# A change to a kernel

A Trainium2 kernel in raw Bass. Each change is traced through the code before it is run; then its result is given, and at the end why.

## The inputs

From the reference program:

~~~python
D_MODEL = 1024
BATCH = 1
SEQ = 1024
DEPTH = 2
GRID_W = 64
CTX_LEN = 256
MIX_WIDTH = D_MODEL
F_GROUPS = 4
F_CH = MIX_WIDTH // 2 // F_GROUPS
F_WIDTH = F_GROUPS * F_CH
H_DIFF = 4
DH = MIX_WIDTH // 2 // H_DIFF // 2
DV = 2 * DH
QK_WIDTH = H_DIFF * 2 * DH
ATT_WIDTH = H_DIFF * DV
F0 = 0
Q0 = F0 + F_WIDTH
K0 = Q0 + QK_WIDTH
V0 = K0 + QK_WIDTH
G0 = V0 + ATT_WIDTH
EVEN_IN = G0 + MIX_WIDTH
CONV_WIDTH = MIX_WIDTH
CONV_K = 3
ODD_IN = 4 * CONV_WIDTH
N_EVEN = (DEPTH + 1) // 2
N_ODD = DEPTH // 2
ROPE_BASE = 10000.0
Q_BLOCK = 128
EPS = 1e-6
ATTN_SCALE = DH ** -0.5
DEPTH_2 = 1
D_RG = D_MODEL
RG_BLOCK_W = 256
RG_BLOCKS = D_RG // RG_BLOCK_W
CONV_W = 4
RG_C = 8.0
HG_EXPAND = 128
HG_HEADS = D_MODEL // HG_EXPAND
HG_DK = HG_EXPAND
HG_DV = D_MODEL // HG_HEADS
HG_CHUNK = 32
F_MIN = 1e-30
D_FF = 4 * D_MODEL
NORM_EPS = 1e-6
SPLIT_SIZES = (D_RG, D_RG, HG_HEADS * HG_DK, HG_HEADS * HG_DK, HG_HEADS * HG_DV, HG_HEADS * HG_DV, D_MODEL, D_MODEL)
def setup_inputs(seed=0):
    out = dict(first_inputs(seed))
    for name, value in second_inputs(seed + 1).items():
        if name != "x":
            out[name + "_2"] = value
    return out
def setup_inputs(seed=0):
    import zlib
    import numpy as np
    out = dict(_drawn_inputs(seed))
    spreads = {}
    factors = {'even_q_norm': 8.0,
     'even_k_norm': 8.0,
     'even_lambda_q1': 8.0,
     'even_lambda_q2': 3.228,
     'even_subln': 6.681,
     'norm_mix_2': 7.257,
     'b_r_2': 45.131,
     'b_i_2': 35.306,
     'hg_norm_2': 24.88,
     'norm_mlp_2': 18.59,
     'norm_final_2': 7.419,
     'conv_b_2': 6.322}
    for name, (base, spread) in spreads.items():
        noise = np.random.default_rng([zlib.crc32(name.encode()), seed]).standard_normal(out[name].shape)
        drawn = base * np.exp(spread * noise) if base else spread * noise
        out[name] = __import__('jax').numpy.asarray(drawn.astype(out[name].dtype))
    for name, factor in factors.items():
        out[name] = (out[name] * factor).astype(out[name].dtype)
    return out
~~~

## The kernel

This version passes the check below. Parts that the changes do not touch are left out, as marked.

~~~python
import concourse.bass as bass
from concourse import mybir
import numpy as np
F32 = mybir.dt.float32
F32R = mybir.dt.float32r
I32 = mybir.dt.int32
ALU = mybir.AluOpType
ACT = mybir.ActivationFunctionType
AX = mybir.AxisListType
P = 128
D = 1024
N = 1024
NC = 256
NK = NC + N
KT = D // P
NT = N // P
GRID_W = 64
GROUPS = 4
HEADS = 4
DH = 64
# ... lines 21 to 24 left out
SCALE = DH ** -0.5
# ... lines 26 to 36 left out
    at, out = 0, {}
# ... lines 38 to 51 left out
def shape_tables():
    ident = np.eye(P, dtype=np.float32)
    ones = np.ones((P, P), np.float32)
    blocks = np.kron(np.eye(2), np.ones((64, 64))).astype(np.float32)
    basic = np.concatenate([ident, ones, blocks], axis=1)
# ... lines 57 to 65 left out
    half = DH // 2
    freqs = (np.float32(10000.0) ** (-np.arange(0, half, 2, dtype=np.float32) / np.float32(half))).astype(np.float32)
    d = np.arange(P) % DH
# ... lines 69 to 73 left out
    for lev in range(LEVELS):
        L = 1 << lev
        t = [x for x in range(P) if (x // L) % 2 == 1]
        for j, tt in enumerate(t):
# ... lines 78 to 83 left out
def build(nc, I, out_dram):
    names = {}
    def sem(name):
        if name not in names:
            names[name] = nc.alloc_semaphore(name)
        return names[name]
    base = 16512
    def at(name, offset, shape, dt=F32):
        return nc.alloc_sbuf_tensor_at(name, [P] + list(shape), dt, offset=base + offset)
    KB = 1024
# ... lines 94 to 100 left out
    ident, ones, blocks = basic[:, 0:P], basic[:, P:2 * P], basic[:, 2 * P:3 * P]
    identb = ident.rearrange("p (a t) -> p a t", a=1).to_broadcast([P, 8, P])
# ... lines 103 to 117 left out
    NLAM = Dv[:, 57:58]
# ... lines 119 to 121 left out
    x0 = y0 + 32 * KB
    t0 = x0 + 32 * KB
    Y = at("Y", y0, [KT, N])
    X = at("X", x0, [KT, N])
# ... lines 126 to 141 left out
    uf = at("uf", x0, [2, N])
    fa = at("fa", x0 + 8 * KB, [2, 2, 2, P])
    fb = at("fb", x0 + 12 * KB, [2, 2, 2, P])
    Zf = at("Zf", x0 + 16 * KB, [2, 4, 2, 2, P])
    tok = at("tok", x0 + 32 * KB, [2, 2, 4, 256])
    chan = at("chan", t0 + 34 * KB, [2 * P])
    qT = at("qT", x0, [HEADS, N])
    kT = at("kT", x0 + 16 * KB, [HEADS, NK])
    vT = at("vT", x0 + 36 * KB, [10, 4 * P])
    s0 = x0 + 56 * KB
    qsq = at("qsq", s0, [NK])
    qR = at("qR", s0 + 5 * KB, [NK])
    rope = at("rope", y0 + 16 * KB, [2, N])
    qz = at("qz", y0 + 24 * KB, [N])
# ... lines 156 to 172 stand in the diff
    sg = at("sg", t0 + 13 * KB, [N])
    cv2 = at("cv2", t0 + 17 * KB, [N])
    xp = at("xp", t0, [N + 3])
    xc = at("xc", t0 + 5 * KB, [2, N])
    xch = at("xch", t0 + 13 * KB, [2, N], F32R)
    mixg = at("mixg", t0 + 13 * KB, [2, N])
    xcl = at("xcl", t0 + 21 * KB, [2, N], F32R)
    gel = at("gel", t0 + 29 * KB, [2, N])
    ra = at("ra", t0 + 37 * KB, [2, N])
    ru = at("ru", t0 + 45 * KB, [N])
# ... lines 183 to 196 left out
    mk = [at(f"mk{lev}", off, [64], I32) for lev, off in enumerate(
# ... lines 198 to 203 left out
    PS = nc.alloc_psum_tensor("PS", [P, 4096], F32)
    def acc(s):
        return PS[:, s * 1024:(s + 1) * 1024]
    def bank(b, n=512, off=0):
        return PS[:, b * 512 + off:b * 512 + off + n]
# ... lines 209 to 237 left out
    def sp_program(sp):
        def unit_from(u, slot, dst, src):
            need = sp.snap(u + 1)
# ... lines 241 to 246 left out
        def units(phase, n_iter, cols, m):
            n = len(cols)
            with sp.Fori(1, n_iter + 1) as i:
                for j, (off, step) in enumerate(cols):
                    col = sp.snap(i * step + (off - step))
                    unit_from(i * n + (BASE[phase] + j - n), j % 2, Wraw[:, j % 2, :, :], m[:, :, bass.ds(col, P)])
# ... lines 253 to 255 left out
        for h in range(2):
            c = slice(h * 512, h * 512 + 512)
            for j in range(4):
                sp.dma_start(X[:, 2 * j:2 * j + 2, c], xk[:, 2 * j:2 * j + 2, c]).then_inc(sem(f"x_loaded{h}{j}"), 16)
# ... lines 260 to 283 left out
        with sp.Fori(0, 4) as i:
            for j, off in enumerate([0, 128, 1024, 1152, None, None, 6144, 6272]):
                u = i * 8 + (BASE["rg"] + j)
                if off is None:
                    blk = sp.snap(i * 1)
                    m = (w_r, w_i)[j - 4]
                    unit_from(u, j % 2, Wraw[:, j % 2, 0:4, :].rearrange("p (k m) c -> p k (m c)", k=2),
                              m[:, bass.ds(blk, 1), :, :].rearrange("p b k m -> p (b k) m"))
                else:
                    col = sp.snap(i * 256 + off)
                    unit_from(u, j % 2, Wraw[:, j % 2, :, :], w_in2[:, :, bass.ds(col, P)])
        with sp.Fori(0, 4) as i:
            for j in range(10):
                col = sp.snap(i * 256 + ((2048, 3072, 4096, 5120, 7168)[j % 5] + 128 * (j // 5)))
                unit_from(i * 10 + (BASE["hg"] + j), j % 2, Wraw[:, j % 2, :, :], w_in2[:, :, bass.ds(col, P)])
        units("ho", 4, [(0, 256), (128, 256)], squares["ho"])
        with sp.Fori(0, 4) as c:
            for j in range(8):
                col = sp.snap(c * 1024 + j * 128)
                unit_from(c * 16 + (BASE["mlp"] + j), j % 2, Wraw[:, j % 2, :, :], w_up[:, :, bass.ds(col, P)])
            for j in range(8):
                chunk = sp.snap(c * 1)
                unit_from(c * 16 + (BASE["mlp"] + 8 + j), j % 2, Wraw[:, j % 2, :, :],
                          w_down[:, bass.ds(chunk, 1), :, j * P:(j + 1) * P].rearrange("p c k m -> p (c k) m"))
        orow = out_dram.rearrange("b (t p) d -> p (b t) d", p=P)
        for t in range(NT):
            sp.wait_ge(sem("os_ready"), t + 1)
            sp.dma_start(orow[:, t, :], os_[:, t % 2, :]).then_inc(sem(f"stored{t % 2}"), 16)
        sp.wait_ge(sem("stored0"), 16 * (NT // 2))
        sp.wait_ge(sem("stored1"), 16 * (NT // 2))
    def pool_program(pool):
        def split(u, slot, tiles=KT):
            pool.wait_ge(hi_ready, u + 1)
            pool.tensor_tensor(Wlo[:, slot, 0:tiles, :], Wraw[:, slot, 0:tiles, :],
                               Whi[:, slot, 0:tiles, :].bitcast(F32), ALU.subtract).then_inc(lo_ready, 1)
        def splits(a, b):
            with pool.Fori(0, (b - a) // 2) as i:
                for s in range(2):
                    split(i * 2 + (a + s), (a + s) % 2)
# ... lines 323 to 344 stand in the diff
                split(i * 8 + (BASE["rg"] + j), j % 2, 4 if j in (4, 5) else KT)
        splits(BASE["hg"], UNITS)
    gate = lambda l: 24 * l + 16
    COPY, IDN, SQRT, SQUARE = ACT.Copy, ACT.Identity, ACT.Sqrt, ACT.Square
    def act_program(act):
        def split(u, slot, load, tiles=KT):
            act.wait_ge(w_loaded[slot], load)
            act.wait_ge(acc_ready, u + 1)
            act.activation(Whi[:, slot, 0:tiles, :], Wraw[:, slot, 0:tiles, :], COPY).then_inc(hi_ready, 1)
        def split_next(i, n, b, tiles=KT):
# ... lines 355 to 357 left out
        def norm(tag, src, n, tiles_hi, shift, b0, squares=True):
            for k in range(KT if squares else 0):
                act.wait_ge(sem("sq_free"), KT * NORM[tag] + k + 1)
                act.activation(sq[:, k % 2, 0:n], src[:, k, 0:n], SQUARE).then_inc(sem("sq_ready"), 1)
            act.wait_ge(sem("sq_free"), KT * (NORM[tag] + 1) + 2)
            act.activation(Rn[:, 0:n], bank(b0, n), SQRT, bias=EPSC, scale=1.0 / D).then_inc(sem("rms_root"), 1)
            if tiles_hi is None:
                return
            for k in range(KT):
                act.wait_ge(sem("scaled"), KT * NORM[tag] + k + 1)
                act.activation(tiles_hi[:, k, 0:n], tn[:, k % 2, 0:n], IDN, bias=shift(k)).then_inc(sem("norm_hi"), 1)
        def square(i, n, b, k, s, tag):
            evacuated(act, i, n, b)
            act.wait_ge(sem("sq_free"), k + (KT * NORM[tag] + 1))
            act.activation((sq2 if tag == "n4" else sq)[:, s, :], X[:, k, :], SQUARE).then_inc(sem("sq_ready"), 1)
        def split_y(tag):
            for k in range(KT):
                act.activation(Hh[:, k, :], Y[:, k, :], COPY).then_inc(sem("y_hi"), 1)
# ... lines 376 to 380 left out
        act.activation(small[:, 0:8], small[:, 0:8], ACT.Exp).then_inc(sem("lb_exp"), 1)
        act.wait_ge(sem("lam_abs"), 1)
        act.activation(small[:, 32:40], small[:, 24:32], ACT.Exp, scale=-1.0).then_inc(sem("lam_exp"), 1)
        act.wait_ge(sem("lamsum"), 1)
        act.activation(small[:, 8:10], bank(0, 2), ACT.Exp).then_inc(sem("lamexp"), 1)
        for h in range(2):
            for k in range(KT):
# ... lines 388 to 391 left out
                act.activation(xsq[:, n % 4, :], X[:, k, h * 512:h * 512 + 512], SQUARE).then_inc(sem("xsq_ready"), 1)
            act.wait_ge(sem("xsq_read"), KT * (h + 1))
            act.activation(Rx[:, h * 512:h * 512 + 512], bank(4 + h), SQRT, bias=EPSC, scale=1.0 / D).then_inc(sem("x_root"), 1)
# ... lines 395 to 397 left out
        for k in range(KT):
# ... lines 399 to 402 left out
            act.activation(tnx[:, k % 2, :], X[:, k, :], IDN, scale=A0[:, k:k + 1], bias=M[:, k, 0:1])
            act.drain()
            act.activation(Hh[:, k, :], tnx[:, k % 2, :], COPY).then_inc(sem("x_hi"), 1)
# ... lines 406 to 414 left out
        def context_root():
            act.wait_ge(sem("csq_read"), KT)
            act.activation(Rc[:, :], bank(6, NC), SQRT, bias=EPSC, scale=1.0 / D).then_inc(sem("c_root"), 1)
            act.dma_start(tok[:, :, :, :, :].rearrange("p h c a n -> p (h c a n)"), nW["token_dft"]).then_inc(sem("tok_loaded"), 16)
        def context_modulate():
            for k in range(KT):
# ... lines 421 to 423 left out
                act.activation(tnc[:, k % 2, :], Xc[:, k, :], IDN, scale=A0c[:, k:k + 1], bias=M[:, k, 1:2])
                act.drain()
                act.activation(Hch[:, k, :], tnc[:, k % 2, :], COPY).then_inc(sem("c_hi"), 1)
        def uf_out(g):
# ... lines 428 to 430 left out
            act.activation(uf[:, g % 2, :], acc(g % 2), COPY).then_inc(acc_free[g % 2], 1)
        def fold_copy(g):
            act.wait_ge(sem("chan_psum"), g + 1)
            act.activation(Zf[:, g % 2, 0:2, :, :, :].rearrange("p a h c n -> p (a h c n)"), bank(6, N), COPY).then_inc(sem("hi_copied"), 1)
        def fourier_out(g):
            act.wait_ge(sem("fourier_psum"), g + 1)
            act.activation(Y[:, g, :].rearrange("p (n a) -> p a n", a=4), bank(6, N).rearrange("p (a n) -> p a n", a=4),
                           COPY).then_inc(sem("fourier_out"), 1)
        def qk_square(c):
# ... lines 440 to 443 left out
            if c >= 4:
                act.activation(qsq[:, N:NK], bank(6, NC), SQUARE)
# ... lines 446 to 448 left out
            if c >= 4:
                act.activation(kraw[:, c % 2, N:NK], bank(6, NC), COPY).then_inc(sem("ctx_free"), 1)
            act.activation((qraw if c < 4 else kraw)[:, c % 2, 0:N], acc(u % 2), COPY).then_inc(acc_free[u % 2], 1)
        def qk_root(c):
            act.wait_ge(sem("qssq"), c + 1)
            act.wait_ge(sem("qR_free"), c + 1)
            act.activation(qR[:, 0:N], bank(4, N), SQRT, bias=EPSC, scale=1.0 / DH)
            if c >= 4:
                act.activation(qR[:, N:NK], bank(7, NC), SQRT, bias=EPSC, scale=1.0 / DH)
            act.drain().then_inc(sem("qroot"), 1)
        def v_copy(c):
# ... lines 460 to 464 left out
            act.activation(qsq[:, 0:N], acc(u % 2), COPY)
            act.activation(qsq[:, N:NK], bank(6, NC), COPY)
# ... lines 467 to 494 left out
        act.wait_ge(sem("qR_free"), 9)
        with act.Fori(0, 2) as i:
            for s in range(2):
                split_next(i, 2, BASE["g"] + s)
                got(act, i, 2, BASE["g"] + s)
                act.wait_ge(sem("sg_free"), i * 2 + (s + 1))
                act.activation((qsq, qR)[s][:, 0:N], acc(s), ACT.Silu).then_inc(acc_free[s], 1)
        with act.Fori(0, 2) as i:
            for s in range(2):
                split_next(i, 2, BASE["g"] + 4 + s)
# ... lines 505 to 530 stand in the diff
        act.dma_start(X[:, :, :].rearrange("p k n -> p (k n)"), nW["x"]).then_inc(sem("x_back"), 16)
        split_y("eo")
        with act.Fori(0, 4) as i:
            for s in range(2):
                split_next(i, 2, BASE["eo"] + s)
                square(i, 2, BASE["eo"] + s, i * 2 + s, s, "n1")
        norm("n1", X, N, Hh, lambda k: M[:, 24 + k, 0:1], 4, squares=False)
        with act.Fori(0, 8) as i:
            b = BASE["oi"]
            split_next(i, 4, b)
            got(act, i, 4, b)
            act.wait_ge(sem("cgs_free"), i + 1)
            act.activation(cgs[:, :], acc(0), COPY).then_inc(acc_free[0], 1)
# ... lines 544 to 551 left out
        with act.Fori(0, 4) as i:
# ... lines 553 to 555 left out
        norm("n2", X, N, Hh, lambda k: ZERO[:, 0:1], 4, squares=False)
        with act.Fori(0, 4) as i:
            b = BASE["rg"]
            for m in range(2):
# ... lines 560 to 562 left out
                act.activation(xp[:, 3:3 + N], acc(m), COPY).then_inc(acc_free[m], 1)
                act.wait_ge(sem("xc_ready"), i * 2 + (m + 1))
                act.activation(xch[:, m, :], xc[:, m, :], COPY).then_inc(sem("xch_ready"), 1)
# ... lines 566 to 572 left out
            act.activation(ra[:, 1, :], bank(4, N), ACT.Sigmoid, bias=P2[:, bass.ds(i * 2 + (COL2["b_r_2"] + 1), 1)]).then_inc(sem("rg_psum_read"), 1)
            act.activation(ra[:, 0, :], acc(0), ACT.Sigmoid, bias=P2[:, bass.ds(i * 2 + COL2["b_r_2"], 1)]).then_inc(acc_free[0], 1)
            split_next(i, 8, b + 5)
            got(act, i, 8, b + 5)
            act.activation(Y[:, i * 2 + 1, :], bank(6, N), ACT.Sigmoid, bias=P2[:, bass.ds(i * 2 + (COL2["b_i_2"] + 1), 1)]).then_inc(sem("rg_psum_read"), 1)
            act.activation(Y[:, i * 2, :], acc(1), ACT.Sigmoid, bias=P2[:, bass.ds(i * 2 + COL2["b_i_2"], 1)]).then_inc(acc_free[1], 1)
            split_next(i, 8, b + 6)
            for m in range(2):
                act.drain()
                act.wait_ge(sem("ru_free"), i * 2 + (m + 1))
                act.activation(ru[:, :], ra[:, m, :], ACT.Tanh, scale=NSPL[:, bass.ds(i * 2 + m, 1)])
                act.drain()
                act.activation(ra[:, m, :], ra[:, m, :], ACT.Exp, scale=SPL[:, bass.ds(i * 2 + m, 1)]).then_inc(sem("a_ready"), 1)
# ... lines 586 to 595 left out
        def head_norm(h):
# ... lines 597 to 600 left out
            act.activation(hroot, hss, SQRT, bias=EPSC, scale=1.0 / P).then_inc(sem("horoot"), 1)
# ... lines 602 to 608 left out
        def f_out(h):
            u = BASE["hg"] + 5 * h + 1
            split_next(0, 2, u)
            if h:
                act.wait_ge(sem("kt_psum"), h)
                act.activation(hkt[:, :], bank(6, N), COPY).then_inc(sem("kt_ready"), 1)
# ... lines 615 to 618 left out
            act.activation(hk[:, :], acc(u % 2), ACT.Sigmoid, scale=-1.0).then_inc(acc_free[u % 2], 1)
        for h in range(HG_HEADS):
# ... lines 621 to 630 left out
            act.activation(hkt[:, :], acc(u % 2), COPY).then_inc(acc_free[u % 2], 1)
            split_next(0, 2, u + 1)
            act.wait_ge(sem("vt_psum"), h + 1)
            act.activation(hvt[:, :], bank(6, N), COPY).then_inc(sem("vt_ready"), 1)
# ... lines 635 to 647 left out
        act.activation(hkt[:, :], bank(6, N), COPY).then_inc(sem("kt_ready"), 1)
# ... lines 649 to 651 left out
        with act.Fori(0, 4) as i:
# ... lines 653 to 655 left out
        norm("n3", X, N, Hh, lambda k: ZERO[:, 0:1], 4, squares=False)
        def mlp_chunk(c, last):
            for k in range(8):
# ... lines 659 to 663 left out
                act.activation(Uh[:, k, :], sq2[:, k % 2, :], COPY).then_inc(sem("uh_ready"), 1)
# ... lines 665 to 673 left out
        for t in range(NT):
# ... lines 675 to 677 left out
            act.activation(os_[:, t % 2, :], acc(t % 2), COPY).then_inc(sem("os_ready"), 1)
    def dve_program(dve):
        stt, tt, ts = dve.scalar_tensor_tensor, dve.tensor_tensor, dve.tensor_scalar
        def norm(tag, src, n, hi, lo, gain, shift):
# ... lines 682 to 684 left out
            for k in range(KT + 1):
                if k < KT:
                    dst = tn[:, k % 2, 0:n] if hi is not None else src[:, k, 0:n]
                    dve.drain()
                    stt(dst, src[:, k, 0:n], gain(k), Rn[:, 0:n], ALU.mult, ALU.mult).then_inc(sem("scaled"), 1)
# ... lines 690 to 699 left out
        def residual(tag, layer):
            with dve.Fori(0, 4) as i:
                for s in range(2):
                    got(dve, i, 2, BASE[tag] + s)
                    k = i * 2 + s
                    if layer is None:
                        tt(X[:, k, :], X[:, k, :], acc(s), ALU.add).then_inc(acc_free[s], 1)
                    else:
                        stt(X[:, k, :], acc(s), M[:, i * 2 + (gate(layer) + s), 0:1], X[:, k, :], ALU.mult,
                            ALU.add).then_inc(acc_free[s], 1)
# ... lines 710 to 732 left out
        def scale_tile(h, k):
            c = slice(h * 512, h * 512 + 512)
            tt(X[:, k, c], X[:, k, c], Rx[:, c], ALU.mult).then_inc(sem("x_scaled"), 1)
        def bias_of(a, n):
            return P1[:, COL1["ada_b"] + a:COL1["ada_b"] + a + n].rearrange("p (a b) -> p a b", b=1).to_broadcast([P, n, 2])
        def modulation(j):
# ... lines 739 to 743 left out
            tt(M[:, 2 * j:2 * j + 2, :], ps[:, 0:2, :], bias_of(2 * j, 2), ALU.add)
            tt(M[:, 8 + 2 * j:10 + 2 * j, :], ps[:, 2:4, :], bias_of(8 + 2 * j, 2), ALU.add)
            dve.drain()
            g = P1[:, COL1["norm_g"] + 2 * j:COL1["norm_g"] + 2 * j + 2]
            stt(A0c[:, 2 * j:2 * j + 2], M[:, 8 + 2 * j:10 + 2 * j, 1], 1.0, g, ALU.add, ALU.mult)
            stt(A0[:, 2 * j:2 * j + 2], M[:, 8 + 2 * j:10 + 2 * j, 0], 1.0, g, ALU.add, ALU.mult)
# ... lines 750 to 767 left out
        ts(w, z, 2.0, None, ALU.add)
        dve.drain()
        dve.reciprocal(w, w)
# ... lines 771 to 775 left out
        ts(pz, s2, 1.0 / 17, None, ALU.mult)
        for q in (15, 13, 11, 9, 7, 5, 3):
            dve.drain()
            stt(pz, pz, 1.0 / q, s2, ALU.add, ALU.mult)
        dve.drain()
        stt(pz, pz, 1.0, w, ALU.add, ALU.mult)
        dve.drain()
        ts(w, lam, -1.0, 0.0, ALU.mult, ALU.max)
        dve.drain()
        stt(pz, pz, 2.0, w, ALU.mult, ALU.add)
        dve.drain()
        ts(SPL, pz, -RG_C, None, ALU.mult)
        ts(NSPL, pz, RG_C, None, ALU.mult)
        sm = small[:, 0:8]
        dve.wait_ge(sem("lb_exp"), 1)
        dve.reciprocal(small[:, 24:32], sm)
# ... lines 792 to 796 left out
        ts(LB, LB, 0.0, 1.0, ALU.max, ALU.min)
        dve.drain()
        ts(OMLB, LB, -1.0, 1.0, ALU.mult, ALU.add)
        ts(SUBG, P1[:, COL1["even_subln"]:COL1["even_subln"] + 1], 1.0 - LAM_INIT, None, ALU.mult)
        dve.wait_ge(sem("lamexp"), 1)
        tt(NLAM, small[:, 9:10], small[:, 8:9], ALU.subtract)
        dve.drain()
        ts(NLAM, NLAM, -LAM_INIT, None, ALU.add)
        dve.drain()
        dve.wait_ge(sem("c_root"), 1)
        dve.reciprocal(Rc[:, :], Rc[:, :])
# ... lines 808 to 810 left out
        for g in range(GROUPS):
# ... lines 812 to 815 left out
            tt(fa[:, :, :, :, :], lo, Z[:, 0:2, :, :, :], ALU.add)
            tt(fb[:, :, :, :, :], lo, Z[:, 0:2, :, :, :], ALU.subtract)
            dve.drain().then_inc(sem("fold_done"), 1)
            tt(Z[:, 0, :, :, :], fa[:, 0, :, :, :], fa[:, 1, :, :, :], ALU.add)
            tt(Z[:, 2, :, :, :], fa[:, 0, :, :, :], fa[:, 1, :, :, :], ALU.subtract)
            tt(Z[:, 1, :, 0, :], fb[:, 0, :, 0, :], fb[:, 1, :, 1, :], ALU.subtract)
            tt(Z[:, 1, :, 1, :], fb[:, 0, :, 1, :], fb[:, 1, :, 0, :], ALU.add)
            tt(Z[:, 3, :, 0, :], fb[:, 0, :, 0, :], fb[:, 1, :, 1, :], ALU.add)
# ... lines 824 to 831 left out
        for c in range(8):
            ph, n, dst, off = ("q", N, qT, 0) if c < 4 else ("k", NK, kT, NC)
# ... lines 834 to 837 left out
            dve.reciprocal(qR[:, 0:n], qR[:, 0:n])
            dve.drain()
            stt(qz[:, :], (qraw if ph == "q" else kraw)[:, s, 0:N], g, qR[:, 0:N], ALU.mult, ALU.mult)
            if ph == "k":
                stt(kT[:, hd, 0:NC], kraw[:, s, N:NK], g, qR[:, N:NK], ALU.mult, ALU.mult)
# ... lines 843 to 848 left out
            tt(dst[:, hd, off:off + N], qz[:, :], qzs[:, :], ALU.add)
            dve.drain()
        with dve.Fori(0, 2) as i:
            for s in range(2):
                h = dve.snap(i * 256 + s * 128)
                dve.wait_ge(sem("v_psum"), i * 2 + (s + 1))
                dve.tensor_copy(vT[:, 2:10, bass.ds(h, P)], bank(4, N).rearrange("p (t v) -> p t v", v=P))
                dve.tensor_copy(vT[:, 0:2, bass.ds(h, P)], bank(7, 2 * P).rearrange("p (t v) -> p t v", v=P))
# ... lines 857 to 860 left out
        def gate_column(t):
            dve.wait_ge(sem("gate_turned"), t + 1)
            tt(M[:, 16 + 2 * t:18 + 2 * t, :], bank(6 + t % 2, 4).rearrange("p (a b) -> p a b", b=2), bias_of(16 + 2 * t, 2), ALU.add).then_inc(sem("gate_done"), 1)
        for u in range(8):
            if u:
                gate_column(2 * u - 2)
                gate_row(2 * u - 1)
                gate_column(2 * u - 1)
            gate_row(2 * u)
            if u < 4:
                evacuated(dve, 0, 2, BASE["g"] + u)
                tt(Y[:, u, :], Y[:, u, :], (qsq, qR)[u % 2][:, 0:N], ALU.mult).then_inc(sem("sg_free"), 1)
        gate_column(14)
        gate_row(15)
        gate_column(15)
# ... lines 876 to 914 stand in the diff
        dve.drain()
        for b in range(8):
            dve.wait_ge(sem("osc_free"), b + 1)
            tt(osc[:, b % 2, :, :], obig[:, 4 * b:4 * b + 4, :],
               ocol[:, 64 + 4 * b:68 + 4 * b].rearrange("p (a b) -> p a b", b=1).to_broadcast([P, 4, P]), ALU.mult).then_inc(sem("osc_ready"), 1)
            dve.wait_ge(sem("oT_psum"), b + 1)
            yv = Y[:, 4 + b // 2, (b % 2) * 512:(b % 2) * 512 + 512]
            stt(yv, bank(6 + b % 2), SUBG, yv, ALU.mult, ALU.mult).then_inc(sem("oT_free"), 1)
        rendezvous("dve", dve)
        split_y("eo")
        dve.wait_ge(sem("x_back"), 16)
        residual("eo", 0)
        norm("n1", X, N, Hh, Hl, lambda k: A1[:, k:k + 1], lambda k: M[:, 24 + k, 0:1])
# ... lines 928 to 931 left out
        with dve.Fori(0, 8) as i:
            b = BASE["oi"]
            w = [P1[:, bass.ds(i + (cw + 8 * t), 1)] for t in range(3)]
# ... lines 935 to 938 left out
            ts(cv[:, :], up[:, 0:N], w[0], None, ALU.mult)
            dve.drain()
            stt(cv2[:, :], up[:, 1:1 + N], w[1], cv[:, :], ALU.mult, ALU.add)
            dve.drain()
            stt(cv[:, :], up[:, 2:2 + N], w[2], cv2[:, :], ALU.mult, ALU.add)
# ... lines 944 to 952 left out
        norm("n2", X, N, Hh, Hl, lambda k: P1[:, COL1["norm_mix_2"] + k:COL1["norm_mix_2"] + k + 1], lambda k: ZERO[:, 0:1])
        dve.memset(xp[:, :], 0.0)
        dve.drain().then_inc(sem("xp_free"), 1)
        with dve.Fori(0, 4) as i:
            b = BASE["rg"]
            for m in range(2):
                w = [P2[:, bass.ds(i * 2 + (COL2["conv_w_2"] + 8 * t + m), 1)] for t in range(4)]
                cb = P2[:, bass.ds(i * 2 + (COL2["conv_b_2"] + m), 1)]
                evacuated(dve, i, 8, b + m)
                ts(xc[:, m, :], xp[:, 3:3 + N], w[3], cb, ALU.mult, ALU.add)
                for t in (2, 1, 0):
                    dve.drain()
                    ins = stt(xc[:, m, :], xp[:, t:t + N], w[t], xc[:, m, :], ALU.mult, ALU.add)
                ins.then_inc(sem("xc_ready"), 1)
# ... lines 967 to 970 left out
            for m in range(2):
# ... lines 972 to 979 left out
                stt(tmp, tmp, 1.0, ru[:, :], ALU.add, ALU.mult).then_inc(sem("w_ready"), 1)
# ... lines 981 to 983 left out
                dve.tensor_tensor_scan(tmp, ra[:, m, :], yf, 0.0, ALU.mult, ALU.add)
# ... lines 985 to 992 left out
        def scores_in(h, lev):
            L = 1 << lev
# ... lines 995 to 1007 left out
        def decay_on(lev):
            L = 1 << lev
# ... lines 1010 to 1015 left out
        def states(h):
            dve.wait_ge(sem("kv_psum"), h + 1)
            for c in range(1, 8):
# ... lines 1019 to 1021 left out
                else:
                    stt(hS[:, c - 1, :], hS[:, c - 2, :], hdec[:, c - 1:c], kv, ALU.mult, ALU.add)
                dve.drain()
            dve.drain().then_inc(sem("states_ready"), 1)
        def row_sums(h):
            dve.wait_ge(sem("hosq"), h + 1)
            dve.tensor_reduce(hss, hg[:, :].rearrange("p (c v) -> p c v", v=P), AX.X, ALU.add).then_inc(sem("hossq"), 1)
        def row_scale(h):
            dve.wait_ge(sem("horoot"), h + 1)
            dve.reciprocal(hroot, hroot)
# ... lines 1032 to 1034 left out
        def mix_in(h):
            dve.drain()
            dve.wait_ge(sem("hoT_psum"), h + 1)
            stt(hm[:, :], bank(6, N), P1[:, COL1["hg_norm_2"]:COL1["hg_norm_2"] + 1], hm[:, :], ALU.mult, ALU.mult)
            dve.drain()
            tt(Y[:, h, :], Y[:, h, :], hm[:, :], ALU.add)
            dve.drain().then_inc(sem("y_done"), 1)
        dve.wait_ge(sem("mk_loaded"), 16 * LEVELS)
        for h in range(HG_HEADS):
# ... lines 1044 to 1049 left out
            ts(hF[:, :], hF[:, :], omlb, lb, ALU.mult, ALU.add)
            ts(hk[:, :], hk[:, :], omlb, None, ALU.mult).then_inc(sem("hk_ready"), 1)
            dve.drain()
            ts(hF[:, :], hF[:, :], F_MIN, None, ALU.max)
# ... lines 1054 to 1087 left out
        norm("n3", X, N, Hh, Hl, lambda k: P2[:, COL2["norm_mlp_2"] + k:COL2["norm_mlp_2"] + k + 1], lambda k: ZERO[:, 0:1])
        dve.drain()
        with dve.Fori(0, 4) as c:
# ... lines 1091 to 1098 left out
            for k in range(8):
                got(dve, c, 16, BASE["mlp"] + 8 + k)
                tt(X[:, k, :], X[:, k, :], acc(k % 2), ALU.add).then_inc(acc_free[k % 2], 1)
            dve.drain()
        dve.drain()
        norm("n4", X, N, None, None, lambda k: P2[:, COL2["norm_final_2"] + k:COL2["norm_final_2"] + k + 1], None)
    def pe_program(pe):
        mm = pe.matmul
        def products(i, n, b, rhs, start=0, kt=KT, first=False):
# ... lines 1108 to 1111 left out
            for h in range(2):
                c = slice(h * 512, h * 512 + 512)
                out = acc(slot)[:, c]
                for k in range(kt):
                    if first and h == 0:
                        first(k)
                    mm(out, Whi[:, slot, k, :], hi[:, k, c], start=(k == 0), stop=False)
                    mm(out, Whi[:, slot, k, :], lo[:, k, c], start=False, stop=False)
                    last = mm(out, Wlo[:, slot, k, :], hi[:, k, c], start=False, stop=(k == kt - 1))
            last.then_inc(acc_ready, 1)
        def unit(i, n, b, rhs=(Hh, Hl), first=False):
            products(i, n, b, rhs, first=first)
        def norm_sum(tag, n, b0, k, s, start=False, stop=False):
            ring = sq2 if tag == "n4" else sq
            pe.wait_ge(sem("sq_ready"), k + (KT * NORM[tag] + 1))
            for c in range(0, n, 512):
                w = min(512, n - c)
                ins = mm(PS[:, b0 * 512 + c:b0 * 512 + c + w], ones, ring[:, s, c:c + w], start=start, stop=stop)
            ins.then_inc(sem("sq_free"), 1)
        def norm_sums(tag, n, b0):
            for k in range(KT):
# ... lines 1133 to 1139 stand in the diff
        pe.sem_inc(acc_free[1], 1)
        pe.wait_ge(sem("const_loaded"), 32)
        pe.wait_ge(sem("mrow_cleared"), 1)
        for t in range(2):
            mm(bank(6 + t, 256), ident, mrow[:, t, :], start=True, stop=True)
        pe.wait_ge(sem("lamprod"), 1)
        mm(bank(0, 2), ones[0:64, :], small[0:64, 16:18], start=True, stop=True).then_inc(sem("lamsum"), 1)
        for h in range(2):
            for k in range(KT):
                n = KT * h + k
                pe.wait_ge(sem("xsq_ready"), n + 1)
                mm(bank(4 + h), ones, xsq[:, n % 4, :], start=(k == 0), stop=(k == KT - 1)).then_inc(sem("xsq_read"), 1)
        def column_tiles(out, W, sem_done):
            for k in range(KT):
                r = 32 * (k % 4)
                ins = mm(out[r:r + 2], cs[:, k, :], W[:, k, :], start=(k < 4), stop=(k >= 4))
            ins.then_inc(sem(sem_done), 1)
        def modulation(j):
# ... lines 1158 to 1168 left out
            for t in range(2):
                for a in range(2):
                    ins = mm(bank(4 + j % 2, 2, 4 * t + 2 * a), mrow[:, t, a * P:(a + 1) * P], pick[:, :], start=True, stop=True)
            ins.then_inc(sem("m_psum"), 1)
        def first_products(k):
            pe.wait_ge(sem("x_lo"), k + 1)
            for u in range(2):
# ... lines 1176 to 1178 left out
                for h in range(2):
                    c = slice(h * 512, h * 512 + 512)
                    mm(acc(u)[:, c], Whi[:, u, k, :], Hh[:, k, c], start=(k == 0), stop=False)
                    mm(acc(u)[:, c], Whi[:, u, k, :], Hl[:, k, c], start=False, stop=False)
                    last = mm(acc(u)[:, c], Wlo[:, u, k, :], Hh[:, k, c], start=False, stop=(k == KT - 1))
# ... lines 1184 to 1196 left out
        for k in range(KT):
# ... lines 1198 to 1200 left out
            mm(bank(6, NC), ones, xsq[:, k % 4, 0:NC], start=(k == 0), stop=(k == KT - 1)).then_inc(sem("csq_read"), 1)
        pe.wait_ge(sem("chan_loaded"), 16)
        def half(u, h):
# ... lines 1204 to 1207 left out
            c = slice(h * 512, h * 512 + 512)
            out = acc(slot)[:, c]
            for k in range(KT):
                mm(out, Whi[:, slot, k, :], Hh[:, k, c], start=(k == 0), stop=False)
                mm(out, Whi[:, slot, k, :], Hl[:, k, c], start=False, stop=False)
                last = mm(out, Wlo[:, slot, k, :], Hh[:, k, c], start=False, stop=(k == KT - 1))
            return last
        def chan_dft(g):
# ... lines 1216 to 1224 left out
            for t in range(NT):
                ins = mm(bank(4 + t // 2, 256, (t % 2) * 256), uf[:, g % 2, t * P:(t + 1) * P], chan[:, :], start=True, stop=True)
            ins.then_inc(sem("chan_psum"), 1)
        def token_dft(g):
# ... lines 1229 to 1232 left out
            for a in range(4):
                for q in range(4):
                    ins = mm(bank(6, 256, a * 256), Zf[:, g % 2, a, q // 2, q % 2, :], tok[:, q // 2, q % 2, a, :], start=(q == 0), stop=(q == 3))
            ins.then_inc(sem("fourier_psum"), 1)
        def qk_sum(c):
# ... lines 1238 to 1240 left out
            for h in range(2):
                ins = mm(bank(4 + h), blocks, qsq[:, h * 512:(h + 1) * 512], start=True, stop=True)
            if c >= 4:
                ins = mm(bank(7, NC), blocks, qsq[:, N:NK], start=True, stop=True)
            ins.then_inc(sem("qssq"), 1)
        def context(u):
            s = u % 2
            for k in range(KT):
                mm(bank(6, NC), Whi[:, s, k, :], Hch[:, k, :], start=(k == 0), stop=False)
                mm(bank(6, NC), Whi[:, s, k, :], Hcl[:, k, :], start=False, stop=False)
                last = mm(bank(6, NC), Wlo[:, s, k, :], Hch[:, k, :], start=False, stop=(k == KT - 1))
            return last
        def v_turn(c):
# ... lines 1254 to 1256 left out
            for t in range(10):
                out = bank(4 + t // 4, P, (t % 4) * P) if t < 8 else bank(7, P, (t - 8) * P)
                ins = pe.transpose(out, qsq[:, t * P:(t + 1) * P], ident)
            ins.then_inc(sem("v_psum"), 1)
# ... lines 1261 to 1311 left out
        def gate_turn(t):
# ... lines 1313 to 1315 left out
            for a in range(2):
                ins = mm(bank(6 + t % 2, 2, 2 * a), vrow[:, a * P:(a + 1) * P], pick[:, :], start=True, stop=True)
            ins.then_inc(sem("gate_turned"), 1)
        pe.wait_ge(sem("v_out"), 5)
        pe.wait_ge(sem("vrow_cleared"), 1)
        for t in range(2):
            mm(bank(4 + t, 256), ident, vrow[:, :], start=True, stop=True)
        gate_tiles(0)
        for u in range(1, 8):
            half(BASE["g"] + u, 0)
            gate_turn(2 * u - 2)
            gate_tiles(2 * u - 1)
            half(BASE["g"] + u, 1).then_inc(acc_ready, 1)
            gate_turn(2 * u - 1)
            gate_tiles(2 * u)
        gate_turn(14)
# ... lines 1332 to 1369 stand in the diff
            for t in range(4):
                ins = pe.transpose(bank(6 + b % 2, P, t * P), osc[:, b % 2, t, :], ident)
            ins.then_inc(sem("oT_psum"), 1)
            pe.drain().then_inc(sem("osc_free"), 1)
        rendezvous("pe", pe)
        def dense(ph, tag, norm_tag):
            unit(0, 2, BASE[ph], first=lambda k: pe.wait_ge(sem("y_lo"), KT * SPLIT[ph] + k + 1))
            unit(0, 2, BASE[ph] + 1)
            norm_sum(norm_tag, N, 4, 0, 0, start=True)
            with pe.Fori(1, 4) as i:
# ... lines 1380 to 1385 left out
        with pe.Fori(0, 8) as i:
            for j in range(4):
                unit(i, 4, BASE["oi"] + j, first=h_tile("n1") if j == 0 else False)
        rendezvous("pe", pe)
        dense("oo", "oo", "n2")
        with pe.Fori(0, 4) as i:
            b = BASE["rg"]
            for j in range(8):
                if j not in (4, 5):
                    unit(i, 8, b + j, first=h_tile("n2") if j == 0 else False)
# ... lines 1396 to 1401 left out
                for m in (1, 0):
                    for h in range(2):
                        c = slice(h * 512, h * 512 + 512)
                        out = (acc(slot) if m == 0 else bank(4 + 2 * slot, N))[:, c]
                        for k in range(2):
                            w = 2 * k + m
                            mm(out, Whi[:, slot, w, :], xch[:, k, c], start=(k == 0), stop=False)
                            mm(out, Whi[:, slot, w, :], xcl[:, k, c], start=False, stop=False)
                            last = mm(out, Wlo[:, slot, w, :], xch[:, k, c], start=False, stop=(k == 1))
# ... lines 1411 to 1414 left out
        def diagonal(h):
# ... lines 1416 to 1418 left out
            for c in range(8):
                t = slice(c * P, (c + 1) * P)
                ins = mm(bank(4, P, c * P), hk[:, t], hq[:, h % 2, t], start=True, stop=True)
            ins.then_inc(sem("diag_psum"), 1)
        def level(h, lev):
            L = 1 << lev
# ... lines 1425 to 1429 left out
            for c, z in enumerate(chunks(hZ[:, lev % 2, :])):
                right = z.rearrange("p (b two l) -> p b two l", two=2, l=L)[:, :, 1, :]
                ins = mm(bank(4 + lev % 2, 64, c * 64).rearrange("p (b l) -> p b l", l=L), z, right, start=True, stop=True)
            ins.then_inc(sem("level_psum"), 1)
        def turned(tile, name):
            for c, x in enumerate(chunks(tile)):
                ins = pe.transpose(bank(6, P, c * P), x, ident)
            ins.then_inc(sem(name), 1)
# ... lines 1438 to 1449 left out
        def increments(h):
            pe.wait_ge(sem("kt_ready"), h + 1)
            for c in range(7):
                t = slice(c * P, (c + 1) * P)
                ins = mm(bank(6, P, c * P), hkt[:, t], hvt[:, t], start=True, stop=True)
            ins.then_inc(sem("kv_psum"), 1)
        def output_rows(h):
            pe.wait_ge(sem("states_ready"), h + 1)
            pe.wait_ge(sem("level_read"), LEVELS * (h + 1))
            for c in range(8):
                t = slice(c * P, (c + 1) * P)
                ins = mm(bank(6, P, c * P), hP[:, t], hvt[:, t], start=True, stop=(c == 0))
                if c:
                    ins = mm(bank(6, P, c * P), hq[:, h % 2, t], hS[:, c - 1, :], start=False, stop=True)
            ins.then_inc(sem("ho_psum"), 1)
# ... lines 1465 to 1509 left out
        def mlp_chunk(c, last):
            for j in range(8):
                unit(c, 16, BASE["mlp"] + j, first=h_tile("n3") if j == 0 else False)
            for j in range(8):
                unit(c, 16, BASE["mlp"] + 8 + j, (Uh, Ul),
                     first=(lambda k: pe.wait_ge(sem("ul_ready"), c * 8 + (k + 1))) if j == 0 else False)
# ... lines 1516 to 1522 left out
        for t in range(NT):
            if t >= 2:
                pe.wait_ge(sem("os_ready"), t - 1)
            for k in range(KT):
                ins = pe.transpose(acc(t % 2)[:, k * P:(k + 1) * P], X[:, k, t * P:(t + 1) * P], ident)
            ins.then_inc(sem("out_psum"), 1)
# ... lines 1529 to 1570 left out
~~~

## The check

Each version is built for the chip and then run in the instruction-level simulator with its race detector on. The run must end, and the outputs must be finite and agree with the reference within bounds. A version can fail by a data race, a semaphore race, a deadlock, NaN or inf, wrong values, a read of memory that it has not written, or a refusal by the build. The simulator fills memory that was never written with NaN and refuses most reads of bytes that still belong to an earlier tile. The race detector takes semaphore waits and drains, with what follows from them, as order. Queue order serves between TensorE's matmuls and transposes, except in the row-tile case below; on another engine it does not order a compute instruction's write after an earlier compute instruction's read, whatever the distance. It also counts as data races, when nothing orders them, two engines on one PSUM bank and 32-partition quadrant, reads included; two matmuls from different row tiles of one tiling mode into one bank and quadrant; and two Pool instructions in which different Q7 cores both read or both write the same 16 partitions, the cores being counted from each operand's start partition. A wait on an engine's compute instruction covers its earlier compute instructions. Most reads of SBUF or PSUM bytes last written under another tensor's name are refused, padding included.

## Change 1, to the kernel above

~~~diff
--- before.py
+++ after.py
@@ -156,17 +156,14 @@
     qraw = at("qraw", x0 + 48 * KB, [2, N])
     kraw = at("kraw", x0 + 46 * KB, [2, NK])
     qzs = at("qzs", y0 + 28 * KB, [N])
-    prob = [[at(f"prob{s}{m}", off, [NK]) for m, off in enumerate(pair)]
-            for s, pair in enumerate(((16 * KB, 21 * KB), (48 * KB, 53 * KB), (26 * KB, 58 * KB)))]
-    obig = at("obig", x0 + 56 * KB, [32, 2 * DH])
-    probT = at("probT", x0 + 72 * KB, [2, 10, P])
-    qs = at("qs", 31 * KB, [2, P])
-    osq = at("osq", 63 * KB, [2, 2 * DH])
-    acol = at("acol", x0 + 82 * KB, [3, 16])
-    ocol = at("ocol", x0 + 82 * KB + 256, [96])
-    osc = at("osc", 16 * KB, [2, 4, P])
-    S0, S1, PT, OUT = 0, NK, 2 * NK, 3 * NK
-    BLOCKS = HEADS * NT
+    prob = at("prob", 0, [2, 2, NK])
+    probT = at("probT", 20 * KB, [2, 10, P])
+    qs = at("qs", 30 * KB, [2, 2, P])
+    acol = at("acol", 32 * KB, [2, 16])
+    ocol = at("ocol", 33 * KB, [96])
+    obig = at("obig", 34 * KB, [32, 2 * DH])
+    osq = at("osq", 50 * KB, [32 // 4, 2 * DH])
+    osc = at("osc", 54 * KB, [2, 4, P])
     cgs = at("cgs", t0, [N])
     up = at("up", t0 + 4 * KB, [N + 2])
     cv = at("cv", t0 + 9 * KB, [N])
@@ -323,22 +320,16 @@
         pool.sem_inc(lo_ready, 2)
         splits(0, BASE["eo"])
         pool.wait_ge(phase_end, 3)
-        def block_query(b):
-            if b >= 2:
-                pool.wait_ge(sem("s0_psum"), 3 * (b - 1))
-                pool.wait_ge(sem("s1_psum"), 3 * (b - 1))
-            pool.tensor_scalar(qs[:, b % 2, :], qT[:, b // NT, (b % NT) * P:(b % NT + 1) * P], SCALE, None,
-                               ALU.mult).then_inc(sem("qs_ready"), 1)
-        def block_square(b):
-            pool.wait_ge(sem("o_ready"), b + 1)
-            if b >= 2:
-                pool.wait_ge(sem("o_summed"), b - 1)
-            pool.tensor_tensor(osq[:, b % 2, :], obig[:, b, :], obig[:, b, :], ALU.mult).then_inc(sem("osq_ready"), 1)
-        for b in range(BLOCKS + 5):
-            if b < BLOCKS:
-                block_query(b)
-            if b >= 5:
-                block_square(b - 5)
+        pool.memset(qs[:, :, :, :], 0.0)
+        pool.drain()
+        with pool.Fori(0, 16) as j:
+            for s in range(2):
+                h, c = pool.snap(j // 4), pool.snap((j % 4) * 256 + s * 128)
+                pool.wait_ge(sem("s_psum"), j * 4 + (2 * s + 2))
+                for m in range(2):
+                    r = slice(64 * m, 64 * m + 64)
+                    pool.tensor_copy(qs[r, s, m, :].rearrange("p (a n) -> p a n", a=1), qT[r, bass.ds(h, 1), bass.ds(c, P)]).then_inc(sem("qs_ready"), 1)
+                    pool.drain()
         splits(BASE["eo"], BASE["rg"])
         with pool.Fori(0, 4) as i:
             for j in range(8):
@@ -505,26 +496,36 @@
                 got(act, i, 2, BASE["g"] + 4 + s)
                 act.activation(Y[:, i * 2 + (4 + s), :], acc(s), ACT.Silu).then_inc(acc_free[s], 1)
         rendezvous("act", act)
-        def exps(b):
-            for m in range(2):
-                act.wait_ge(sem("negmax"), 2 * b + m + 1)
-                act.activation(prob[b % 3][m][:, :], PS[:, (S0, S1)[m]:(S0, S1)[m] + NK], ACT.Exp,
-                               bias=acol[:, b % 3, 5 + m:6 + m], accum_out=acol[:, b % 3, 7 + m:8 + m]).then_inc(sem("exp_ready"), 1)
-        def weights_out(b):
-            act.wait_ge(sem("pt_psum"), b + 1)
-            if b:
-                act.wait_ge(sem("o_psum"), b)
-            act.activation(probT[:, b % 2, :, :].rearrange("p t n -> p (t n)"), PS[:, PT:PT + NK], COPY).then_inc(sem("pt_ready"), 1)
-        def output_out(b):
-            act.wait_ge(sem("o_psum"), b + 1)
-            act.activation(obig[:, b, :], PS[:, OUT:OUT + P], IDN, scale=acol[:, b % 3, 9:10]).then_inc(sem("o_ready"), 1)
-        for c in range(BLOCKS + 4):
-            if c >= 4:
-                output_out(c - 4)
-            if 3 <= c < BLOCKS + 3:
-                weights_out(c - 3)
-            if c < BLOCKS:
-                exps(c)
+        def exps(i, s, m):
+            if m == 0:
+                act.wait_ge(sem("o_psum"), i + (s + 1))
+            act.wait_ge(sem("negmax"), i * 2 + (2 * s + m + 1))
+            act.activation(prob[:, s, m, :], PS[:, 1536 * m:1536 * m + NK], ACT.Exp, bias=acol[:, s, 2 + m:3 + m],
+                           scale=SCALE, accum_out=acol[:, s, 4 + m:5 + m]).then_inc(sem("exp_ready"), 1)
+        def weights_out(i, s, g):
+            n = 4 if g < 2 else 2
+            act.wait_ge(sem("pt_psum"), i * 3 + (3 * s + g + 1))
+            act.activation(probT[:, s, 4 * g:4 * g + n, :], bank(6 + g % 2, n * P).rearrange("p (t n) -> p t n", n=P),
+                           COPY).then_inc(sem("pt_ready"), 1)
+        def output_out(i, s):
+            act.wait_ge(sem("o_psum"), i + (s + 3))
+            act.activation(obig[:, i + s, :], bank(7, P), IDN, scale=acol[:, s, 6:7]).then_inc(sem("o_ready"), 1)
+        def tile_pair(i, s, back):
+            weights_out(back, 1 - s, 0)
+            weights_out(back, 1 - s, 1)
+            exps(i, s, 0)
+            weights_out(back, 1 - s, 2)
+            exps(i, s, 1)
+            output_out(back, 1 - s)
+        exps(0, 0, 0)
+        exps(0, 0, 1)
+        with act.Fori(0, 15) as j:
+            tile_pair(j * 2, 1, j * 2)
+            tile_pair(j * 2 + 2, 0, j * 2)
+        tile_pair(30, 1, 30)
+        for g in range(3):
+            weights_out(30, 1, g)
+        output_out(30, 1)
         act.wait_ge(sem("ossq"), 1)
         act.activation(ocol[:, 32:64], ocol[:, 0:32], SQRT, bias=EPSC, scale=1.0 / (2 * DH)).then_inc(sem("oroot"), 1)
         rendezvous("act", act)
@@ -876,39 +877,34 @@
         dve.drain()
         stt(A1, M[:, 32:40, 0], 1.0, P1[:, COL1["norm_g"] + 8:COL1["norm_g"] + 16], ALU.add, ALU.mult)
         rendezvous("dve", dve)
-        def shifts(b):
-            s = b % 3
-            for i in range(2):
-                dve.wait_ge(sem("s0_psum"), 3 * b + i + 1)
-                dve.reduce_max(acol[:, s, i:i + 1], bank(i), AX.X)
-            dve.wait_ge(sem("s0_psum"), 3 * b + 3)
-            dve.wait_ge(sem("s1_psum"), 3 * b + 3)
-            dve.reduce_max(acol[:, s, 2:4], bank(2).rearrange("p (m n) -> p m n", m=2), AX.X)
-            dve.drain()
-            dve.tensor_reduce(acol[:, s, 5:6], acol[:, s, 0:3], AX.X, ALU.max, negate=True).then_inc(sem("negmax"), 1)
-            dve.reduce_max(acol[:, s, 4:5], bank(3, N), AX.X)
-            dve.drain()
-            dve.tensor_reduce(acol[:, s, 6:7], acol[:, s, 3:5], AX.X, ALU.max, negate=True).then_inc(sem("negmax"), 1)
-        def combine(b):
-            s = b % 3
-            dve.wait_ge(sem("exp_ready"), 2 * b + 2)
-            if b >= 3:
-                dve.wait_ge(sem("o_ready"), b - 2)
-            dve.reciprocal(acol[:, s, 9:11], acol[:, s, 7:9])
-            dve.drain()
-            stt(acol[:, s, 11:12], acol[:, s, 7:8], acol[:, s, 10:11], NLAM, ALU.mult, ALU.mult)
-            dve.drain()
-            stt(prob[s][0][:, :], prob[s][1][:, :], acol[:, s, 11:12], prob[s][0][:, :], ALU.mult, ALU.add).then_inc(sem("weights_ready"), 1)
-        def block_sum(b):
-            dve.wait_ge(sem("osq_ready"), b + 1)
-            dve.tensor_reduce(ocol[:, b:b + 1], osq[:, b % 2, :], AX.X, ALU.add).then_inc(sem("o_summed"), 1)
-        for c in range(BLOCKS + 6):
-            if c < BLOCKS:
-                shifts(c)
-            if 1 <= c < BLOCKS + 1:
-                combine(c - 1)
-            if c >= 6:
-                block_sum(c - 6)
+        def front(i, s):
+            for m in range(2):
+                dve.wait_ge(sem("s_psum"), i * 2 + (2 * s + m + 5))
+                dve.reduce_max(acol[:, s, m:m + 1], PS[:, 1536 * m:1536 * m + NK], AX.X)
+                dve.drain()
+                ts(acol[:, s, 2 + m:3 + m], acol[:, s, m:m + 1], -SCALE, None, ALU.mult).then_inc(sem("negmax"), 1)
+        def combine(i, s):
+            dve.wait_ge(sem("exp_ready"), i * 2 + (2 * s + 2))
+            dve.reciprocal(acol[:, s, 6:8], acol[:, s, 4:6])
+            dve.drain()
+            stt(acol[:, s, 8:9], acol[:, s, 4:5], acol[:, s, 7:8], NLAM, ALU.mult, ALU.mult)
+            dve.drain()
+            stt(prob[:, s, 0, :], prob[:, s, 1, :], acol[:, s, 8:9], prob[:, s, 0, :], ALU.mult, ALU.add).then_inc(sem("weights_ready"), 1)
+        front(0, 0)
+        combine(0, 0)
+        with dve.Fori(0, 15) as j:
+            for s in (1, 0):
+                front(j * 2 + (0 if s else 2), s)
+                combine(j * 2 + (0 if s else 2), s)
+        front(30, 1)
+        combine(30, 1)
+        dve.wait_ge(sem("o_ready"), 32)
+        for q in range(4):
+            o8 = obig[:, 8 * q:8 * q + 8, :]
+            tt(osq[:, :, :], o8, o8, ALU.mult)
+            dve.drain()
+            dve.tensor_reduce(ocol[:, 8 * q:8 * q + 8], osq[:, :, :], AX.X, ALU.add)
+            dve.drain()
         dve.drain().then_inc(sem("ossq"), 1)
         dve.wait_ge(sem("oroot"), 1)
         dve.reciprocal(ocol[:, 64:96], ocol[:, 32:64])
@@ -1133,7 +1129,7 @@
                 norm_sum(tag, n, b0, k, k % 2, k == 0, k == KT - 1)
         def h_tile(tag):
             return lambda k: pe.wait_ge(sem("norm_lo"), KT * NORM[tag] + k + 1)
-        for name, n in (("osc_free", 2), ("sq_free", 2)):
+        for name, n in (("s_psum", 4), ("o_psum", 2), ("osc_free", 2), ("sq_free", 2)):
             pe.sem_inc(sem(name), n)
         pe.sem_inc(acc_ready, 2)
         pe.sem_inc(acc_free[0], 1)
@@ -1332,38 +1328,48 @@
         gate_tiles(15)
         gate_turn(15)
         rendezvous("pe", pe)
-        def scores(b):
-            s, h = b % 2, b // NT
-            pe.wait_ge(sem("qs_ready"), b + 1)
-            if b:
-                pe.wait_ge(sem("exp_ready"), 2 * b)
-            for i, (k1, w1, k0, w0) in enumerate(((0, 256, 0, 512), (256, 512, 512, 512), (768, 512, 1024, 256))):
-                mm(PS[:, S1 + k1:S1 + k1 + w1], qs[64:128, s, :], kT[64:128, h, k1:k1 + w1], start=True, stop=True).then_inc(sem("s1_psum"), 1)
-                if i == 2:
-                    pe.wait_ge(sem("s1_psum"), 3 * b + 1)
-                mm(PS[:, S0 + k0:S0 + k0 + w0], qs[0:64, s, :], kT[0:64, h, k0:k0 + w0], start=True, stop=True).then_inc(sem("s0_psum"), 1)
-        def turn(b):
-            pe.wait_ge(sem("weights_ready"), b + 1)
-            if b:
-                pe.wait_ge(sem("pt_ready"), b)
-            if b >= 2:
-                pe.wait_ge(sem("o_ready"), b - 1)
+        def scores(i, s, m, first=False):
+            h = pe.snap(i // 8)
+            pe.wait_ge(sem("qs_ready"), i * 2 + (2 * s + 2))
+            if not first:
+                pe.wait_ge(sem("exp_ready"), i * 2 + (2 * s + m - 1))
+            for c in range(0, NK, 512):
+                w = min(512, NK - c)
+                ins = mm(PS[:, 1536 * m + c:1536 * m + c + w].rearrange("p (a n) -> p a n", a=1), qs[:, s, m, :],
+                         kT[:, bass.ds(h, 1), c:c + w], start=True, stop=True)
+            ins.then_inc(sem("s_psum"), 1)
+        def turn(i, s, g, first=False):
+            if g == 0:
+                pe.wait_ge(sem("weights_ready"), i + (s + 1))
+            if g == 1 and not first:
+                pe.wait_ge(sem("o_ready"), i + s)
+            elif g == 2 or (g == 0 and not first):
+                pe.wait_ge(sem("pt_ready"), i * 3 + (3 * s + g // 2))
+            for t in range(4 * g, min(4 * g + 4, 10)):
+                ins = pe.transpose(bank(6 + g % 2, P, (t % 4) * P), prob[:, s, 0, t * P:(t + 1) * P], ident)
+            ins.then_inc(sem("pt_psum"), 1)
+        def output(i, s):
+            hc = pe.snap((i // 8) * P)
+            pe.wait_ge(sem("pt_ready"), i * 3 + (3 * s + 3))
             for t in range(10):
-                ins = pe.transpose(PS[:, PT + t * P:PT + (t + 1) * P], prob[b % 3][0][:, t * P:(t + 1) * P], ident)
-            ins.then_inc(sem("pt_psum"), 1)
-        def output(b):
-            h = b // NT
-            pe.wait_ge(sem("pt_ready"), b + 1)
-            for t in range(10):
-                ins = mm(PS[:, OUT:OUT + P], probT[:, b % 2, t, :], vT[:, t, h * P:(h + 1) * P], start=(t == 0), stop=(t == 9))
+                ins = mm(bank(7, P), probT[:, s, t, :], vT[:, t, bass.ds(hc, P)], start=(t == 0), stop=(t == 9))
             ins.then_inc(sem("o_psum"), 1)
-        for c in range(BLOCKS + 3):
-            if c < BLOCKS:
-                scores(c)
-            if 2 <= c < BLOCKS + 2:
-                turn(c - 2)
-            if c >= 3:
-                output(c - 3)
+        def tile_pair(i, s, back, first=False):
+            scores(i, s, 0)
+            turn(back, 1 - s, 0, first)
+            turn(back, 1 - s, 1, first)
+            scores(i, s, 1)
+            turn(back, 1 - s, 2, first)
+            output(back, 1 - s)
+        scores(0, 0, 0, True)
+        scores(0, 0, 1, True)
+        tile_pair(0, 1, 0, True)
+        with pe.Fori(1, 16) as j:
+            tile_pair(j * 2, 0, j * 2 - 2)
+            tile_pair(j * 2, 1, j * 2)
+        for g in range(3):
+            turn(30, 1, g)
+        output(30, 1)
         for b in range(8):
             pe.wait_ge(sem("osc_ready"), b + 1)
             pe.wait_ge(sem("oT_free"), b + 1)
~~~

### Trace

1. Hunks in order.
 - Buffers: `prob` [2,2,1280] at 0 KB, `probT` 20 KB, `qs` 30 KB, `acol` 32 KB, `ocol` 33 KB, `obig` 34 KB, `osq` 50 KB, `osc` 54 KB. `S0`, `S1`, `PT`, `OUT`, `BLOCKS` go.
 - Pool: memset of `qs`, then 16 trips of two tiles copying `qT` halves; `osq` work leaves Pool.
 - ACT: `exps`, `weights_out` in three groups, `output_out`, with `acol` slots T%2.
 - DVE: `front`, `combine`, then `osq` and `ocol` in four batches.
 - PE start: `s_psum` +4, `o_psum` +2.
 - PE: scores at columns 0..1279 (banks 0-2) and 1536..2815 (banks 3-5), transposes in banks 6 and 7, output in bank 7.

2. Space. `prob` is 2·2·1280·4 = 20480 B, ending at 20 KB. `probT` is 10240 B, ending at 30 KB. `qs` is 2048 B, ending at 32 KB. `acol` is 128 B and `ocol` 384 B. `obig` is 16384 B, ending at 50 KB, `osq` 4096 B to 54 KB, and `osc` 4096 B to 58 KB. No two overlap. `qT`, `kT`, `vT` and `Y` sit at y0 and above. The lines that place y0 are left out, but the old code used offsets up to 64 KB here.

3. Does anything live at 0-16 KB or 32-48 KB, which the old layout avoided? The nearest printed users of the likely occupants, `Hh` and `Hl`, are `half(...)` before the rendezvous and `split_y("eo")` after the next one. The declarations and any DMA into these ranges are left out, so this stays as a residual risk.

4. Pool first trips. `memset(qs)` then `pool.drain()`, so the copy that starts at partition 64 (Q7 cores counted from there) is ordered after the memset. Tile T=2j+s: h = j//4 equals T//8, column (j%4)·256+s·128 equals (T%8)·128. T=0 waits `s_psum` ≥ 2 and T=1 waits ≥ 4, both met by the initial 4. T=2 waits ≥ 6, which is 4 plus the two score sets of tile 0. T=31 waits ≥ 64, both sets of tile 29. Slot reuse is guarded.

5. Zero rows: does K=128 spoil a 64-deep product? `qs[r, s, m, :]` writes only rows of half m; the other half stays zero from the memset, and `kT` is finite there. The product is the old one. `qs_ready` reaches 2T+2 after both copies, exactly the wait in `scores`. No SCALE is applied here; it moves into ACT's `scale=SCALE` and DVE's `-SCALE` times the max. The sign is right.

6. Scores banks. T, m waits `exp_ready` ≥ 2T+m-1, the count after exps of tile T-1, map m. T=1, m=0: 1. T=31, m=1: 62. The DVE read of the same banks precedes because `exps` waits `negmax` from the `ts` after the drain. While DVE reads banks 3-5 for m=1, ACT reads 0-2. Each matmul piece (512, 512, 256) starts on a bank edge and stays in one bank.

7. DVE `front`: waits 2T+m+5; PE's count after T, m is 4+2T+m+1. Equal. `negmax` count 2T+m+1 matches ACT's wait.

8. Transposes. g=0 waits `weights_ready` ≥ T+1 and `pt_ready` ≥ 3T, so bank 6 is read out from g=2 of T-1. g=1 waits `o_ready` ≥ T, so output T-1 has left bank 7. g=2 waits `pt_ready` ≥ 3T+1, so g=0 of T is copied. `output` waits 3T+3, so g=1 is read out of bank 7 before it is overwritten. Tile 0 has `first`, and banks 6 and 7 were last used before the rendezvous. Columns: t=8, 9 go to bank 6 columns 0 and 128, and ACT reads n=2 tiles from `bank(6)`. Correct.

9. ACT reuse of `prob[:, s]`: `exps` with m=0 waits `o_psum` ≥ T+1. Output T makes the count T+3, so T+1 is output T-2. That implies turns of T-2 and the `stt` of T-2. `probT[s]` is rewritten by `weights_out(T)`, later on the same engine than `exps(T,0)`, which waited for output T-2. T=0 and T=1 need 1 and 2, met by the initial 2.

10. `acol` slots: could two slots be too few, where three stood? Columns 0:2 are rewritten after DVE drains. Columns 2:4 are rewritten by `front(T)` after `combine(T-2)` waited both exps of T-2. Columns 4:6 are rewritten by ACT after `o_psum` for T-2. Column 6 is read by ACT `output_out(T-2)`; DVE's `reciprocal` of T waits `exp_ready` ≥ 2T+2, and `output_out(T-2)` stands earlier on ACT. That wait covers it. Columns 7 and 8 have DVE drains between.

11. Loops. PE: tiles 0, then 1, then j=1..15 gives 2..31; backs are 2j-1 and 2j. The tail turns and outputs 31. ACT: tiles 0, then 2j+1 and 2j+2 for j=0..14, reaching 30, then 31; backs 2j, 2j+1, 30, tail 31. DVE: 0, 1..30, then 31. All cover 32.

12. Deadlock, middle pair T. PE issues scores(T,0), needing exp(T-1,0), then turn groups 0 and 1 of T-1, needing `combine(T-1)` and `output_out(T-2)`, all in earlier pairs. ACT copies groups 0 and 1, then exps(T,0), whose max needs only scores(T,0). PE's scores(T,1) needs exp(T-1,1), done. Turn group 2 needs group 0's copy, done. Then ACT copies group 2, PE outputs, ACT does exps(T,1) from scores(T,1), then `output_out(T-1)`. No cycle.

13. Tail. DVE waits `o_ready` ≥ 32, squares 8 rows at a time, drains, reduces, drains; all of `ocol[:, 0:32]` is written before `ossq`. `osc` is written by DVE before PE reads it, under that name. The removed waits `osq_ready` and `o_summed` guarded only Pool's squares, now on DVE.

14. Legality. Pool touches only SBUF. PE reads SBUF and writes PSUM. Each DVE tensor op has at most one PSUM input. `pe.snap(i // 8)` with a Python 0, and `//` and `%` on loop variables, depend on the builder; the Trainium skill does not say.

15. Weighing. No fault follows from the printed lines. The riskiest access is `reciprocal(acol[:, s, 6:8])` against ACT's read of column 6, closed by `dve.wait_ge(sem("exp_ready"), i * 2 + (2 * s + 2))`. What remains is unseen occupancy of 0-16 and 32-48 KB and builder handling of `snap`. The forecast is a pass.

Verdict before the run: it passes the check (chance of passing: 85 in 100).

### Result

The version passed the check. It also gave the right result on a Trainium2 chip.

## Why change 1 passed

A near version deadlocked:

~~~text
DeadlockException: Deadlock detected!
simulate(): machine quiescent with 30 timeline(s) still parked — deadlock:
  Core 0: PE waits for PL, PL waits for PE.
  The program has branches, so an instruction said to be still to come may never run.
  Core 0: PE is stuck at I-6683 (Matmult, kernel.py:1338): qs_ready (Sem133) is 0 and must be >= 2. PL I-761 (TensorCopy, kernel.py:331) would add 1, but comes 2 instructions after I-13356, where PL is stuck; 3 more instructions would add to it.
[cut]
~~~

From that version to this one:

~~~diff
--- before.py
+++ after.py
@@ -1130,5 +1130,5 @@
         def h_tile(tag):
             return lambda k: pe.wait_ge(sem("norm_lo"), KT * NORM[tag] + k + 1)
-        for name, n in (("osc_free", 2), ("sq_free", 2)):
+        for name, n in (("s_psum", 4), ("o_psum", 2), ("osc_free", 2), ("sq_free", 2)):
             pe.sem_inc(sem(name), n)
         pe.sem_inc(acc_ready, 2)
~~~

The easiest place to break was the start of a ring of waits. Pool fills `qs` for tile 0 only after `pool.wait_ge(sem("s_psum"), j * 4 + (2 * s + 2))`, which is 2. PE's first scores wait `qs_ready` ≥ 2, and only PE increments `s_psum`. The line `for name, n in (("s_psum", 4), ("o_psum", 2), ("osc_free", 2), ("sq_free", 2)):` opens the ring. Tiles 0 and 1 need 2 and 4, and tile 2 needs 6, which is 4 plus tile 0's two score sets. DVE's offset of 5 counts the same 4.

The near version lacks both seeds. Its message shows the ring closed: PE at a Matmult with `qs_ready` 0 where 2 is needed, and Pool stuck two instructions before the TensorCopy that would add 1. The message does not print Pool's wait; by the code it is likely `s_psum` ≥ 2.

The `o_psum` seed of 2 does the same for ACT: `exps` of tiles 0 and 1 waits 1 and 2, while output 0 needs tile 0's exps. Its lack alone was not run. The deciding rule, that a ring of waits needs a count from outside it, comes from the code, and the message confirms it.

The trace in hindsight. The forecast was right. Steps 4 and 9 decided it: step 4 closes the ring with "both met by the initial 4", and step 9 closes ACT's with "met by the initial 2". Both recount correctly, as do steps 6 to 8 and 11. 

Step 12 argues only a middle pair and omits `qs_ready`; step 4 supplies the start-up counts. Step 15 named column 6 of `acol` as the riskiest access; its wait does cover ACT's earlier read, but the seeds were the more fragile place.

Step 3 rested on left-out declarations and step 14 on builder behaviour. The simulator's pass settles both for the checker: no conflict in the newly used ranges, and the `snap` expressions build. The chip run gave the right result too.

To carry over. When a pipeline is rewritten so that a producer waits on its consumer's counter from the first tile, check that the counter is seeded outside the ring, and that every other wait on it includes the seed.
